# Ten-stage token stack with attention, feed-forward, gated and pooling layers

A Trainium2 kernel in Tile, and a series of changes to it. Each change is traced through the code, then its result is given.

`main_line` runs stages `first` to `last` over 256 tokens held in the two tiles `g.x`, and each stage ends in a normalisation by `b_ln`, `b_rms` or `b_last`. `Sched` steps Python generators against a modelled clock, which decides the order in which instructions are written and the bank tag a thread is handed, and `mm` and `tr` issue to the PE under `manual_schedule(engines=PE_ONLY)`. `Stream` loads weight pieces by DMA and splits each into `hi` on the scalar engine and `lo` on GpSimd or the vector engine. The printed products with weight pieces are each three matmuls (hi·hi, hi·lo, lo·hi) summed in a PSUM bank. The framework derives all semaphores from the reads and writes of the tiles, and a tile gets a slot of its tag's ring at its first write.

## The inputs

The reference program's inputs, by name, type and shape:

~~~text
x: float32 [1, 256, 1024]
hy_w_in: float32 [1, 1024, 3072]
diff_lambda: float32 [1, 4, 64]
diff_subln: float32 [1, 128]
hy_w_out: float32 [1, 1024, 1024]
gla_w_in: float32 [1, 1024, 3088]
gla_w_gate_up: float32 [1, 16, 512]
gla_b_gate: float32 [1, 512]
gla_norm: float32 [1, 256]
gla_w_out: float32 [1, 1024, 1024]
ln_mix_g: float32 [2, 1024]
ln_mix_b: float32 [2, 1024]
ffn_w1: float32 [2, 1024, 4096]
ffn_w2: float32 [2, 4096, 1024]
ln_ffn_g: float32 [2, 1024]
ln_ffn_b: float32 [2, 1024]
mem_2: float32 [1, 256, 1024]
attn_norm_2: float32 [1, 1024]
attn_w_qkv_2: float32 [1, 1024, 1536]
attn_q_gain_2: float32 [1, 64]
attn_k_gain_2: float32 [1, 64]
attn_w_o_2: float32 [1, 1024, 1024]
pool_norm_2: float32 [1, 1024]
pool_w_2: float32 [1, 4, 256, 256]
pool_scale_2: float32 [1, 1024]
xattn_norm_2: float32 [2, 1024]
mem_norm_2: float32 [2, 1024]
xattn_w_q_2: float32 [2, 1024, 1024]
xattn_w_kv_2: float32 [2, 1024, 2048]
xattn_w_o_2: float32 [2, 1024, 1024]
ffn_norm_2: float32 [2, 1024]
ffn_w_up_2: float32 [2, 1024, 5632]
ffn_conv_w_2: float32 [2, 3, 5632]
ffn_conv_b_2: float32 [2, 5632]
ffn_w_down_2: float32 [2, 2816, 1024]
final_norm_2: float32 [1024]
~~~

## The kernel

This version passes the check below. Parts that the changes do not touch are left out, as marked.

~~~python
import math
from contextlib import ExitStack, nullcontext
import numpy as np
import concourse.bass as bass
import concourse.tile as tile
from concourse import mybir
from concourse._compat import with_exitstack
import concourse._compat as _compat
def _quiet(msg, *args, **kwargs):
    pass
_compat.warn_once_per_call_stack = _quiet
_compat.log.warn_once_per_call_stack = _quiet
try:
    bass.log.warn_once_per_call_stack = _quiet
except Exception:
    pass
F32 = mybir.dt.float32
F32R = mybir.dt.float32r
BF = mybir.dt.bfloat16
I32 = mybir.dt.int32
AF = mybir.ActivationFunctionType
OP = mybir.AluOpType
AX = mybir.AxisListType
P = 128
S = 256
D = 1024
KT = D // P
ALPHA = 4 ** 0.25
LN_EPS = 1e-5
EPS = 1e-6
NEG = -1e30
# ... lines 32 to 35 left out
LAG = 4
POOL_REACH = 8
WARM = 14
DELAY = 2
PE_ONLY = {mybir.EngineType.PE}
# ... lines 41 to 43 left out
    def __init__(self):
        self.time = None
class Need:
    def __init__(self, *tags, n=1):
        self.tags, self.n = tags, n
class Sched:
    def __init__(self, banks):
        self.clk = 0.0
        self.threads = []
        self.slots = {k: [0.0] * n for k, n in {**banks, **LIMITS}.items()}
        self.n = 0
    def spawn(self, gen, prio=0):
        self.n += 1
        self.threads.append([prio, self.n, gen, self.clk])
    def set(self, ev, lat):
        ev.time = self.clk + lat
    def take(self, tag):
        sl = self.slots[tag]
        sl.remove(min(sl))
    def free(self, tag, lat):
        self.slots[tag].append(self.clk + lat)
    def _when(self, th):
        w = th[3]
        if isinstance(w, Event):
            return math.inf if w.time is None else w.time
        if isinstance(w, Need):
            best = math.inf
            for tag in w.tags:
                sl = sorted(self.slots[tag])
                if len(sl) >= w.n:
                    best = min(best, sl[w.n - 1])
            return best
        return w
    def _send(self, th):
        w = th[3]
        if isinstance(w, Need):
            for tag in w.tags:
                sl = sorted(self.slots[tag])
                if len(sl) >= w.n and sl[w.n - 1] <= self.clk:
                    return tag
        return None
    def run(self):
        while self.threads:
            ready = [th for th in self.threads if self._when(th) <= self.clk]
            if not ready:
                t = min(self._when(th) for th in self.threads)
                assert t < math.inf, "threads wait for each other"
# ... lines 91 to 98 left out
            if isinstance(w, (Event, Need)):
                th[3] = w
            else:
                th[3] = self.clk + w
def bcast_rows(ap, n):
    return bass.AP(tensor=ap.tensor, offset=ap.offset, ap=[[0, P], [1, n]])
class Stream:
    def __init__(self, g, order, pool, tag, width, bufs_raw, bufs, ahead, lo):
        self.g, self.order, self.pool = g, order, pool
        self.tag, self.width, self.br, self.b, self.ahead, self.lo = tag, width, bufs_raw, bufs, ahead, lo
        self.ready, self.i, self.scaled = [], 0, {}
    def make(self):
        g, nc = self.g, self.g.nc
        if self.i >= len(self.order):
            return
        t, w = self.tag, self.width
        raw = self.pool.tile([P, w], F32, name=f"{t}_raw", tag=f"{t}_raw", bufs=self.br)
        nc.sync.dma_start(raw, self.order[self.i])
        if self.i in self.scaled:
            self.scaled[self.i](raw)
        hi = self.pool.tile([P, w], F32R, name=f"{t}_hi", tag=f"{t}_hi", bufs=self.b)
        lo = self.pool.tile([P, w], F32R, name=f"{t}_lo", tag=f"{t}_lo", bufs=self.b)
        nc.scalar.activation(hi, raw, AF.Copy)
        eng = nc.gpsimd if self.lo[self.i] == "P" else nc.vector
        eng.tensor_tensor(lo, raw, hi, op=OP.subtract)
        self.i += 1
        self.ready.append((hi, lo))
    def get(self):
        while len(self.ready) <= self.ahead and self.i < len(self.order):
            self.make()
        return self.ready.pop(0)
def mm(g, out, a, b, start, stop, shared=False):
    n = 1
    for d in b.shape[1:]:
        n *= d
    rate = {F32: 4.0, F32R: 1.0 if n >= 256 else 4.0, BF: 1.0}[b.dtype]
    g.s.clk += max(n, 64) * rate / 2.4 + 1.5
    with g.tc.manual_schedule(engines=PE_ONLY):
        return g.nc.tensor.matmul(out, lhsT=a, rhs=b, start=start, stop=stop, skip_group_check=shared)
def tr(g, out, in_):
    g.s.clk += 108
    with g.tc.manual_schedule(engines=PE_ONLY):
        return g.nc.tensor.transpose(out, in_, g.ident)
def pt(g, tag):
    g.s.take(tag)
    return bank(g, "f" if tag == "t" and g.memkv is None else "b")
def bank(g, tag):
    return g.ps.tile([P, 512], F32, name=f"p{tag}", tag=tag, bufs={"b": 6, "f": 2}[tag])
def small(g, n, name, kind=""):
    return g.sm.tile([P, n], F32, name=name, tag=f"sm{kind}{n}", bufs=6 if kind else 12)
BANKS = {"acc": 4, "s": 2, "t": 2}
LIMITS = {"heads": 2, "decays": 2, "atts": 1}
EV = 1500
RS_C = 1.8352552276023457e-20
RS_C2 = RS_C * RS_C
def rstd_of(g, v, n, kind=""):
    nc = g.nc
    f = small(g, n, "rsf", kind)
    h = small(g, n, "rsh", kind)
    q = small(g, n, "rsq", kind)
    y = small(g, n, "rsy", kind)
    nc.vector.tensor_scalar(f.bitcast(I32), v.bitcast(I32), -1, 1, op0=OP.bitwise_xor, op1=OP.logical_shift_right)
    if n == 1:
        nc.vector.tensor_scalar(f, f, RS_C, None, op0=OP.mult)
        nc.vector.scalar_tensor_tensor(h, f, v, f, op0=OP.mult, op1=OP.mult)
        nc.vector.tensor_scalar(q, h, 0.375, -1.25, op0=OP.mult, op1=OP.add)
        nc.vector.tensor_scalar(q, q, h, 1.875, op0=OP.mult, op1=OP.add)
        nc.vector.tensor_mul(y, q, f)
        nc.vector.scalar_tensor_tensor(h, y, v, y, op0=OP.mult, op1=OP.mult)
    else:
        nc.vector.tensor_scalar(f, f, RS_C, None, op0=OP.mult)
        nc.vector.tensor_mul(h, f, f)
        nc.vector.tensor_mul(h, h, v)
        nc.vector.tensor_scalar(q, h, 0.375, -1.25, op0=OP.mult, op1=OP.add)
        nc.vector.tensor_mul(q, q, h)
        nc.vector.scalar_tensor_tensor(y, q, 1.875, f, op0=OP.add, op1=OP.mult)
        nc.vector.tensor_mul(h, y, y)
        nc.vector.tensor_mul(h, h, v)
    r = small(g, n, "rsr", kind)
    nc.vector.tensor_scalar(q, h, -0.5, 1.5, op0=OP.mult, op1=OP.add)
    nc.vector.tensor_mul(r, q, y)
    return r
def split_ps(g, hi, lo, ps, scale=None):
    nc = g.nc
    if scale is None:
        nc.scalar.activation(hi, ps, AF.Copy)
        nc.vector.tensor_tensor(lo, ps, hi, op=OP.subtract)
    else:
        nc.scalar.activation(hi, ps, AF.Copy, scale=scale)
        nc.vector.scalar_tensor_tensor(lo, ps, scale, hi, op0=OP.mult, op1=OP.subtract)
def split_sb(g, hi, lo, src):
    nc = g.nc
    nc.scalar.activation(hi, src, AF.Copy)
    nc.vector.tensor_tensor(lo, src, hi, op=OP.subtract)
class Act:
    def __init__(self, g):
        self.hi = g.act.tile([P, KT, S], F32R, name="aT_hi", tag="aT_hi", bufs=2)
        self.lo = g.act.tile([P, KT, S], F32R, name="aT_lo", tag="aT_lo", bufs=2)
        self.ev = [Event(), Event()]
def transpose_in(g, z, tok, xT):
    for q in range(2):
        tag = yield Need("t")
        ps = pt(g, tag)
        for j in range(4):
            k = 4 * q + j
            tr(g, ps[:, j * P:(j + 1) * P], z[:, k * P:(k + 1) * P])
        o = (slice(None), slice(4 * q, 4 * q + 4), slice(tok * P, (tok + 1) * P))
        split_ps(g, xT.hi[o], xT.lo[o], ps.rearrange("p (j t) -> p j t", j=4))
        g.s.free(tag, EV)
        yield 0
    g.s.set(xT.ev[tok], 1300)
def load_gain(g, ap):
    t = g.gb.tile([P, D], F32, name="gainb", tag="gainb", bufs=2)
    g.nc.sync.dma_start(t, bcast_rows(ap, D))
    return t
def halves():
    return [slice(0, 512), slice(512, 1024)]
def behind(g, tok):
    return g.tc.issue_after(g.tail_ins) if tok == 1 else nullcontext()
def ln_ops(g, tok, accs, gain, bias, y):
    nc = g.nc
    x = g.x[tok]
    st = g.sm.tile([P, 2, 6], F32, name="bst", tag="bst", bufs=4)
    mv = small(g, 2, "bmv")
    v = small(g, 1, "bv")
    for h, c in enumerate(halves()):
        nc.vector.scalar_tensor_tensor(y[:, c], x[:, c], ALPHA, accs[h], op0=OP.mult, op1=OP.add)
        nc.vector.bn_stats(st[:, h], y[:, c])
    nc.vector.bn_aggr(mv, st)
    nc.vector.tensor_scalar(v, mv[:, 1:2], LN_EPS, None, op0=OP.add)
    r = rstd_of(g, v, 1)
    for c in halves():
        nc.vector.scalar_tensor_tensor(y[:, c], y[:, c], mv[:, 0:1], gain[:, c], op0=OP.subtract, op1=OP.mult)
    for c in halves():
        g.tail_ins = nc.vector.scalar_tensor_tensor(x[:, c], y[:, c], r, bias[:, c], op0=OP.mult, op1=OP.add).ins
def sum_squares(g, tok, h, ss, junk):
    g.nc.scalar.activation(junk[:, halves()[h]], g.x[tok][:, halves()[h]], AF.Square, scale=1.0 / 32, accum_out=ss[:, h:h + 1])
def rms_ops(g, tok, ss, gain, out):
    nc = g.nc
    v = small(g, 1, "bv")
    nc.vector.tensor_scalar(v, ss[:, 0:1], ss[:, 1:2], EPS, op0=OP.add, op1=OP.add)
    r = rstd_of(g, v, 1)
    for c in halves():
        g.tail_ins = nc.vector.scalar_tensor_tensor(out[:, c], g.x[tok][:, c], r, gain[:, c],
                                                    op0=OP.mult, op1=OP.mult).ins
def pre_rms(g, tok, gain, y):
    nc = g.nc
    for c in halves():
        g.tail_ins = nc.vector.tensor_mul(y[:, c], g.x[tok][:, c], gain[:, c]).ins
    ss = small(g, 2, "ssq")
    junk = g.k4("junk")
    for h in range(2):
        sum_squares(g, tok, h, ss, junk)
    v = small(g, 1, "bv")
    nc.vector.tensor_scalar(v, ss[:, 0:1], ss[:, 1:2], EPS, op0=OP.add, op1=OP.add)
    g.r2[tok] = rstd_of(g, v, 1, "r2")
    return y
def b_ln(g, tok, accs, gain, bias, nxt, gain2=None):
    y = g.k4("y")
    with behind(g, tok):
        ln_ops(g, tok, accs, gain, bias, y)
        src = g.x[tok]
        if gain2 is not None:
            src = pre_rms(g, tok, gain2, y)
    for _ in range(2):
        g.s.free("acc", 2000)
    if nxt is not None:
        yield 4200 if gain2 is None else 5200
        yield from transpose_in(g, src, tok, nxt)
def b_rms(g, tok, accs, gain, nxt, out=None):
    nc = g.nc
    x = g.x[tok]
    y = g.k4("y") if out is None else out
    ss = small(g, 2, "ssq")
    with behind(g, tok):
        for h, c in enumerate(halves()):
            nc.vector.tensor_add(x[:, c], x[:, c], accs[h])
            sum_squares(g, tok, h, ss, y)
        rms_ops(g, tok, ss, gain, y)
    for _ in range(2):
        g.s.free("acc", 2000)
    if isinstance(nxt, list):
        yield 3800
        g.s.set(nxt[tok], 0)
    elif nxt is not None:
        yield 3800
        yield from transpose_in(g, y, tok, nxt)
def b_last(g, tok, accs, gain, store):
    nc = g.nc
    x = g.x[tok]
    y = g.k4("y")
    ss = small(g, 2, "ssq")
    v = small(g, 1, "bv")
    with behind(g, tok):
        for h, c in enumerate(halves()):
            nc.vector.tensor_add(x[:, c], x[:, c], accs[h])
            sum_squares(g, tok, h, ss, y)
            nc.gpsimd.tensor_mul(x[:, c], x[:, c], gain[:, c])
        nc.vector.tensor_scalar(v, ss[:, 0:1], ss[:, 1:2], EPS, op0=OP.add, op1=OP.add)
        r = rstd_of(g, v, 1)
        a, b = halves()
        nc.scalar.activation(y[:, a], x[:, a], AF.Copy, scale=r)
        nc.scalar.dma_start(store[:, a], y[:, a])
        g.tail_ins = nc.vector.tensor_scalar(y[:, b], x[:, b], r, None, op0=OP.mult).ins
        nc.sync.dma_start(store[:, b], y[:, b])
    yield 0
def s_gemm(g, out, xT, piece):
    wh, wl = piece
    for k in range(KT):
        c = slice(k * P, (k + 1) * P)
        mm(g, out, wh[:, c], xT.hi[:, k], k == 0, False)
        mm(g, out, wl[:, c], xT.hi[:, k], False, False)
        mm(g, out, wh[:, c], xT.lo[:, k], False, k == KT - 1)
        if k % 2:
            yield 0
def m_group(g, xT, done):
    pieces = []
    for tok in range(2):
        t = slice(tok * P, (tok + 1) * P)
        yield xT.ev[tok]
        tag = yield Need("acc")
        acc = pt(g, tag)
        for q in range(4):
            if tok == 0:
                pieces.append(g.w.get())
            wh, wl = pieces[q]
            for j in range(2):
                k = 2 * q + j
                c = slice(j * 512, (j + 1) * 512)
                mm(g, acc, xT.hi[:, k, t], wh[:, c], k == 0, False)
                mm(g, acc, xT.hi[:, k, t], wl[:, c], False, False)
                mm(g, acc, xT.lo[:, k, t], wh[:, c], False, k == KT - 1)
                yield 0
        g.s.spawn(done(tok, acc))
        yield 0
def m_ktile(g, accs, lhi, llo, piece, first, last):
    wh, wl = piece
    for h, c in enumerate(halves()):
        mm(g, accs[h], lhi, wh[:, c], first, False)
        mm(g, accs[h], lhi, wl[:, c], False, False)
        mm(g, accs[h], llo, wh[:, c], False, last)
        yield 0
def tail_part(g, accs, tok, tail, first=False):
    t = slice(tok * P, (tok + 1) * P)
    for h, c in enumerate(halves()):
        for i, (hi, lo, (wh, wl)) in enumerate(tail):
            mm(g, accs[h], hi[:, t], wh[:, c], False, False)
            mm(g, accs[h], hi[:, t], wl[:, c], False, False)
            mm(g, accs[h], lo[:, t], wh[:, c], False, i == len(tail) - 1)
            yield 0
def take_accs(g):
    yield Need("acc", n=4)
    return [[pt(g, "acc") for _ in range(2)] for _ in range(2)]
def out_proj(g, aT, ready, finish):
    accs = None
    tail = []
    for k in range(KT):
        yield ready[k]
        if accs is None:
            accs = yield from take_accs(g)
            g.out_started = True
            g.prep()
        piece = g.w.get()
        if k >= KT - LAG:
            tail.append((aT.hi[:, k], aT.lo[:, k], piece))
            continue
        for tok in range(2):
            t = slice(tok * P, (tok + 1) * P)
            yield from m_ktile(g, accs[tok], aT.hi[:, k, t], aT.lo[:, k, t], piece, k == 0, False)
    for tok in range(2):
# ... lines 369 to 371 left out
def ffn_plan(n, ng):
    plan = [("M", 0)]
    j = 0
    for i in range(ng, n):
        plan.append(("U", i))
        if i == ng:
            continue
        for _ in range(2):
            if j <= i - DELAY and j < n - LAG - 2:
                plan.append(("D", j))
                j += 1
    return plan + [("D", i) for i in range(j, n - LAG)]
def ffn(g, n, ng, group, make, finish, mem):
    accs, hs, evs = None, {}, []
    for op, i in ffn_plan(n, ng):
        if op == "M":
            evs = yield from group(hs)
        elif op == "U":
            hs[i] = yield from make(i)
            with_mem(g, mem, i, n)
            if i == n // 2:
                g.prep()
        else:
            if accs is None:
                for ev in evs:
                    yield ev
                accs = yield from take_accs(g)
            piece = g.w.get()
            for tok in range(2):
                t = slice(tok * P, (tok + 1) * P)
                yield from m_ktile(g, accs[tok], hs[i][0][:, t], hs[i][1][:, t], piece, i == 0, False)
    tail = [(*hs[i], g.w.get()) for i in range(n - LAG, n)]
    for tok in range(2):
        yield from tail_part(g, accs[tok], tok, tail)
        g.s.spawn(finish(tok, accs[tok]))
    yield 0
def ffn_order(ups, downs, ng, per):
    n = len(downs)
    out = []
    for op, i in ffn_plan(n, ng):
        out += {"M": ups[0:4], "U": ups[i * per:(i + 1) * per], "D": downs[i:i + 1]}[op]
    return out + list(downs[n - LAG:])
def heads_T(g, src, dsts, tok, n):
# ... lines 415 to 419 left out
    for i, dst in enumerate(dsts):
# ... lines 421 to 424 left out
        elif i == 0:
            nc.scalar.activation(o, p, AF.Copy, scale=g.half[:, 0:1])
        else:
            nc.vector.tensor_scalar(o, p, g.half[:, 1:2], None, op0=OP.mult)
    g.s.free(tag, EV)
def stage_hy(g, xT, finish):
    nc, A, s = g.nc, g.A, g.s
    k4, k2 = g.k4, g.k2
    ch = g.big.tile([P, CH_N], F32, name="c_hy", tag="c", bufs=1)
    nc.sync.dma_start(ch, A["c_hy"])
    neg = g.sm.tile([P, P], BF, name="negm", tag="negm", bufs=1)
    nc.vector.tensor_copy(neg, ch[:, 0:P])
    def tab(off, half, tok):
        c = off + tok * 3 * half
        return ch[:, c:c + half], ch[:, c + half:c + 3 * half]
    lam4 = k2("lam4", F32).rearrange("p (a d) -> p a d", d=64)
    nc.sync.dma_start(lam4[:, 0:4], bcast_rows(A["diff_lambda"], 256).rearrange("p (a d) -> p a d", a=4))
    nc.vector.tensor_tensor(lam4[:, 4:6], lam4[:, 0:4:2], lam4[:, 1:4:2], op=OP.mult)
    lsum = small(g, 2, "lsum")
    nc.vector.tensor_reduce(lsum, lam4[:, 4:6], axis=AX.X, op=OP.add)
    lexp = small(g, 2, "lexp")
    nc.scalar.activation(lexp, lsum, AF.Exp)
    lam = g.sm.tile([P, 1], F32, name="lam")
    lam_init = 0.8 - 0.6 * math.exp(-0.3 * 0)
    nc.vector.tensor_sub(lam, lexp[:, 0:1], lexp[:, 1:2])
    nc.vector.tensor_scalar(lam, lam, lam_init, None, op0=OP.add)
    sub = g.sm.tile([P, 1], F32, name="sub")
    nc.sync.dma_start(sub, A["subln"])
    nc.vector.tensor_scalar(sub, sub, 1.0 - lam_init, None, op0=OP.mult)
    aT = Act(g)
    ready = [Event() for _ in range(KT)]
    Q, EVQ, V = {}, {}, {}
    for name, n in (("dq", 2), ("dk", 1), ("mq", 1), ("mk", 1), ("dv", 0), ("mv", 0)):
        Q[name] = [k4(f"{name}T{i}").rearrange("p (h s) -> p h s", h=4) for i in range(n)]
        EVQ[name] = [Event(), Event()]
        if n == 0:
            V[name] = [k2(f"{name}{t}", F32) for t in range(2)]
    def qk_done(name, off, half):
        nh = 256 // half
        def th(tok, acc):
            cos, sin = tab(off, half, tok)
            ab = k4(name + "ab")
            a, b = ab[:, 0:512], ab[:, 512:1024]
# ... lines 468 to 481 left out
    def v_done(name):
        def th(tok, acc):
            nc.scalar.activation(V[name][tok], acc, AF.Copy)
            s.free("acc", EV)
            s.set(EVQ[name][tok], EV)
            yield 0
        return th
    o = [k2(f"do{t}").rearrange("p (h d) -> p h d", h=4) for t in range(2)]
    left = [4]
    def mask_scores(ps):
        mm(g, ps, g.identb, neg, False, True)
# ... lines 493 to 655 left out
    def make(i):
        tag = yield Need("s")
        ps = pt(g, tag)
        yield from s_gemm(g, ps[:, 0:S], xT, g.w.get())
        r = g.k2("fr", F32).rearrange("p (a s) -> p a s", a=2)
        h = g.k2("fh", F32R).rearrange("p (a s) -> p a s", a=2)
        nc.scalar.activation(r[:, 0], ps[:, 0:S], AF.Relu)
        act = nc.scalar.activation(h[:, 0], r[:, 0], AF.Square)
        nc.vector.tensor_mul(r[:, 1], r[:, 0], r[:, 0])
        g.mark = act.ins, nc.vector.tensor_sub(h[:, 1], r[:, 1], h[:, 0]).ins
        s.free(tag, EV)
        return h[:, 0], h[:, 1]
    yield from ffn(g, N1, 4, group, make, finish, 0)
def pre_gla(g):
    nc, A = g.nc, g.A
    k4, k2 = g.k4, g.k2
    mats = g.big.tile([P, 9, P], F32R, name="gmats", tag="c", bufs=1)
# ... lines 673 to 683 left out
def stage_gla(g, xT, finish):
# ... lines 685 to 702 left out
    def v_done(c):
        def th(tok, acc):
            nc.scalar.activation(v[tok][:, c * 512:(c + 1) * 512], acc, AF.Copy)
            s.free("acc", EV)
            s.set(ev_v[c][tok], EV)
            yield 0
        return th
    def gates():
# ... lines 711 to 714 left out
        for t in range(2):
# ... lines 716 to 727 left out
            yield 0
    def s_tile(i, dst, scale, ev):
        tag = yield Need("s")
        ps = pt(g, tag)
        yield from s_gemm(g, ps[:, 0:S], xT, g.w.get())
        nc.scalar.activation(dst, ps[:, 0:S], AF.Copy, scale=scale)
        s.free(tag, EV)
        if ev is not None:
            s.set(ev, EV)
    def tags():
        return ("s", "t") if g.out_started else ("acc",)
    def head(h):
# ... lines 740 to 745 left out
        for t in range(2):
            E = k4("gE").rearrange("p (l i) -> p l i", l=8)
# ... lines 748 to 776 left out
        for t in range(2):
# ... lines 778 to 795 left out
            at = g.sm.tile([P, P], F32, name="gat", tag="gat", bufs=4)
# ... lines 797 to 801 left out
        ab = g.sm.tile([P, P], F32, name="gab", tag="gab", bufs=2)
# ... lines 803 to 871 left out
def stage_attn(g, xT, finish):
# ... lines 873 to 895 left out
    def head_rms(acc, nh, tok):
        sq = k2("asq", F32)[:, 0:nh * 64]
        nc.scalar.activation(sq, acc, AF.Square, scale=g.r2[tok])
        vv = small(g, nh, "avv")
        nc.vector.tensor_reduce(vv, sq.rearrange("p (h d) -> p h d", d=64), axis=AX.X, op=OP.add)
        nc.vector.tensor_scalar(vv, vv, 1.0 / 64, EPS, op0=OP.mult, op1=OP.add)
        r = g.sm.tile([P, nh], F32, name="arq", tag=f"arq{nh}", bufs=4 if nh == 8 else 1)
        nc.vector.tensor_scalar(r, rstd_of(g, vv, nh), g.r2[tok], None, op0=OP.mult)
        return r
    def kv_done(tok, acc):
        nc.scalar.activation(v[:, tok], acc[:, S:512], AF.Copy, scale=g.r2[tok])
        a = rope(acc[:, 0:S], 4, tabs[:, tok, 1])
        r = head_rms(acc[:, 0:S], 4, tok)
        ah = a.rearrange("p (h d) -> p h d", d=64)
        nc.vector.tensor_tensor(ah, ah, r[:, :, None].to_broadcast([P, 4, 64]), op=OP.mult)
        s.free("acc", 2000)
        yield 5000
        yield from heads_T(g, a, [kT], tok, 2)
        s.set(ev_k[tok], EV)
    rq = {}
    def q_done(i):
        def th(tok, acc):
            a = rope(acc, 8, tabs[:, tok, 0])
            rq[i, tok] = head_rms(acc, 8, tok)
            s.free("acc", 2500)
            yield 3000
            yield from heads_T(g, a, qT[i], tok, 4)
            s.set(ev_q[i][tok], EV)
        return th
# ... lines 925 to 987 left out
class Mem:
    def __init__(self, g, l):
        nc, A = g.nc, g.A
        self.g, self.l, self.n = g, l, 0
        self.hi = g.mem.tile([P, KT, S], F32R, name="mT_hi", tag="mT_hi", bufs=1)
        self.lo = g.mem.tile([P, KT, S], F32R, name="mT_lo", tag="mT_lo", bufs=1)
        kT = g.mem.tile([P, KT, S], F32, name="mkT", tag="mkT", bufs=1)
        v = g.mem.tile([P, 2, D], F32, name="mv", tag="mv", bufs=1)
# ... lines 996 to 1051 left out
    def rest(self):
        clk = self.g.s.clk
        with self.g.tc.high_priority(offset=-1000000):
            while self.n < 12:
                self.step()
        self.g.s.clk = clk
MEM_STEPS = (9, 11)
def with_mem(g, l, i, n):
    if g.memkv is None or l >= g.mem_layers:
        return
    first, last = 8, n - 4
    if i == first - 4:
        g.m = Mem(g, l)
    if first <= i <= last:
        while g.m.n < MEM_STEPS[l] * (i - first + 1) // (last - first + 1):
            g.m.step()
    if i == last:
        g.m.rest()
def stage_xattn(g, l, xT, finish):
# ... lines 1071 to 1077 left out
    def tags():
        return ("t",) if g.out_started else ("t", "acc")
# ... lines 1080 to 1122 left out
    def q_done(tok, acc):
        q = k2("xq", F32)
        nc.scalar.activation(q, acc, AF.Copy, scale=1.0 / 16)
        s.free("acc", 800)
        yield 900
        yield from heads_T(g, q, [qT[0]], tok, 4)
        if tok == 1:
            for h in range(2):
                s.set(ev_q[h], EV)
    yield from m_group(g, xT, q_done)
    for n in range(4, KT):
        tag = yield Need("s")
        ps = pt(g, tag)
        yield from s_gemm(g, ps[:, 0:S], xT, g.w.get())
        nc.scalar.activation(qT[n // 4][:, n % 4], ps[:, 0:S], AF.Copy, scale=1.0 / 16)
        s.free(tag, EV)
        if n % 2:
            s.set(ev_q[n // 2], EV)
    yield from out_proj(g, aT, ready, finish)
def stage_cffn(g, l, xT, finish):
    nc, A, s = g.nc, g.A, g.s
    cw = g.sm.tile([P, 2 * N2, 4], F32, name="convp", tag="convp", bufs=1)
    nc.sync.dma_start(cw, A["conv"][l].rearrange("p (n c) -> p n c", c=4))
    def conv(j, c, ps):
        nc.scalar.activation(c, ps, AF.Identity, bias=cw[:, j, 3:4], scale=cw[:, j, 1:2])
        nc.vector.scalar_tensor_tensor(c[:, 1:S], ps[:, 0:S - 1], cw[:, j, 0:1], c[:, 1:S], op0=OP.mult, op1=OP.add)
        nc.vector.scalar_tensor_tensor(c[:, 0:S - 1], ps[:, 1:S], cw[:, j, 2:3], c[:, 0:S - 1],
                                       op0=OP.mult, op1=OP.add)
    def gate(a, b):
        act = nc.scalar.activation(a, a, AF.Silu)
        g.mark = act.ins, nc.vector.tensor_mul(a, a, b).ins
        h = g.k2("fh", F32R).rearrange("p (a s) -> p a s", a=2)
        split_sb(g, h[:, 0], h[:, 1], a)
        return h[:, 0], h[:, 1]
    def pair():
        c = g.k2("cc", F32).rearrange("p (a s) -> p a s", a=2)
        return c[:, 0], c[:, 1]
    def group(hs):
        ev = [Event()]
        u = []
        def th(tok, acc):
            u.append(g.k2("cu", F32))
            nc.scalar.activation(u[tok], acc, AF.Copy)
            s.free("acc", 800)
# ... lines 1167 to 1184 left out
    def make(i):
        c = pair()
        for e in range(2):
            tag = yield Need("s")
            ps = pt(g, tag)
            yield from s_gemm(g, ps[:, 0:S], xT, g.w.get())
            conv(2 * i + e, c[e], ps[:, 0:S])
            s.free(tag, 2000)
        return gate(*c)
    yield from ffn(g, N2, 2, group, make, finish, l + 1)
def scale_pool(g, scale, e):
    def do(raw):
        w = raw.rearrange("p (g k c) -> p g k c", g=2, k=2)
        v = scale[:, e * 512:(e + 1) * 512].rearrange("p (g c) -> p g c", g=2)
        g.nc.gpsimd.tensor_tensor(w, w, v[:, :, None, :].to_broadcast([P, 2, 2, S]), op=OP.mult)
    return do
def stage_pool(g, z, ev_z, pm, finish):
# ... lines 1202 to 1204 left out
    ps = []
    reach = (slice(0, P + POOL_REACH), slice(P - POOL_REACH, S))
    for t in range(2):
        yield ev_z[t]
        for c in range(KT):
            if t == 0 and c % 2 == 0:
                tag = yield Need("acc", "s")
                ps.append((tag, pt(g, tag)))
            tag, bank_ = ps[c // 2]
            o = bank_[:, (c % 2) * S:(c % 2 + 1) * S]
# ... lines 1215 to 1219 left out
        yield 0
    pieces = [g.w.get() for _ in range(2)]
    for tok in range(2):
        yield Need("acc", n=2)
        accs = [pt(g, "acc") for _ in range(2)]
        t = slice(tok * P, (tok + 1) * P)
        for gr in range(4):
            wh, wl = pieces[gr // 2]
            o = accs[gr // 2][:, (gr % 2) * S:(gr % 2 + 1) * S]
            for k in range(2):
                c = slice(((gr % 2) * 2 + k) * S, ((gr % 2) * 2 + k + 1) * S)
                mm(g, o, aT.hi[:, 2 * gr + k, t], wh[:, c], k == 0, False)
                mm(g, o, aT.hi[:, 2 * gr + k, t], wl[:, c], False, False)
                mm(g, o, aT.lo[:, 2 * gr + k, t], wh[:, c], False, k == 1)
        s.spawn(finish(tok, accs))
        yield 0
def main_line(g, out, first, last):
    nc, tc, A, s = g.nc, g.tc, g.A, g.s
    def scratch(stack, n4, n2):
        pool = stack.enter_context(tc.tile_pool(name="scr", bufs=1, reuse_waits="tile"))
        g.big = pool
        g.k4 = lambda name, dt=F32: pool.tile([P, 1024], dt, name=name, tag="k4", bufs=n4)
        g.k2 = lambda name, dt=F32: pool.tile([P, 512], dt, name=name, tag="k2", bufs=n2)
    st1 = ExitStack()
    if first <= 2:
        scratch(st1, 14, 12)
    xT = Act(g)
    if first == 4:
        g4 = load_gain(g, A["attn_norm_2"])
    for t in range(2):
        src = g.x[t]
        if first == 4:
            src = g.sm.tile([P, D], F32, name=f"z4{t}")
            pre_rms(g, t, g4, src)
        s.spawn(transpose_in(g, src, t, xT))
    g.memkv = None
    g.mem_layers = 2 if last >= 8 else 1 if last >= 5 else 0
    st2 = ExitStack()
    for i in range(first, last + 1):
        if i == max(first, 3):
            st1.close()
            if last >= 5:
                g.mem = st2.enter_context(tc.tile_pool(name="mem", bufs=1, reuse_waits="tile"))
                fo = []
                for ap in mem_order(A, 0) + mem_order(A, 1):
                    fo += [ap[:, 0:512], ap[:, 512:1024]]
                g.fw = Stream(g, fo, g.mem, "fw", 512, 3, 3, 2, "D" * len(fo))
                g.memkv = [None, None]
            scratch(st2, 4, 11)
        nxt = Act(g) if i not in (6, 9) else None
        if i == last and last < 9:
            nxt = None
        c = {}
        if i < 4:
            def prep(i=i, c=c):
                which = "mix" if i % 2 == 0 else "ffn"
                c["gain"] = load_gain(g, A[f"ln_{which}_g"][i // 2])
                c["bias"] = load_gain(g, A[f"ln_{which}_b"][i // 2])
                c["gain2"] = None
                if i == 3 and last > 3:
                    c["gain2"] = g.k4("gain2")
                    nc.sync.dma_start(c["gain2"], bcast_rows(A["attn_norm_2"], D))
                if i < last and i in (1, 3):
                    g.pre = (pre_gla, pre_attn)[i // 2](g)
            def fin(tok, accs, c=c, nxt=nxt):
                return b_ln(g, tok, accs, c["gain"], c["bias"], nxt, c["gain2"])
            g.prep = prep
            yield from (stage_hy, stage_ffn, stage_gla, stage_ffn)[i](g, xT, fin)
        else:
            def prep(i=i, c=c):
                c["gain"] = load_gain(g, {4: A["xattn_norm_2"][0], 5: A["ffn_norm_2"][0], 6: A["pool_norm_2"],
                                          7: A["xattn_norm_2"][1], 8: A["ffn_norm_2"][1], 9: A["final_norm_2"]}[i])
                if i == 6:
                    scale = load_gain(g, A["pool_scale_2"])
                    for e in range(2):
                        g.w.scaled[g.pool_at + e] = scale_pool(g, scale, e)
                    for gi in range(4):
                        pm.append(g.k2(f"pm{gi}").rearrange("p (t s) -> p t s", t=2))
                        nc.sync.dma_start(pm[gi], A["c_pool"][:, gi * 512:(gi + 1) * 512].rearrange(
                            "p (t s) -> p t s", t=2))
            if i == 6:
                zt = [g.k4(f"pz{t}") for t in range(2)]
                ev_z = [Event(), Event()]
                pm = []
            def fin(tok, accs, i=i, c=c, nxt=nxt):
                if i == 6:
                    return b_rms(g, tok, accs, c["gain"], ev_z, out=zt[tok])
                if i == 9:
                    return b_last(g, tok, accs, c["gain"], out[tok * P:(tok + 1) * P])
                return b_rms(g, tok, accs, c["gain"], nxt)
            g.prep = prep
            if i == 4:
# ... lines 1312 to 1315 left out
            elif i in (6, 9):
                yield from stage_cffn(g, (i - 6) // 3, xT, fin)
            else:
                yield from stage_pool(g, zt, ev_z, pm, fin)
        xT = nxt
    yield 20000
    if last < 9:
        for t in range(2):
            nc.sync.dma_start(out[t * P:(t + 1) * P], g.x[t])
    st2.close()
    if first <= 2 and last < 3:
        st1.close()
@with_exitstack
def build(ctx, tc, A, out, first=0, last=9):
# ... lines 1330 to 1334 left out
    def pool(name, space=None):
        kw = {} if space is None else {"space": space}
        return ctx.enter_context(tc.tile_pool(name=name, bufs=1, **kw))
    cp = pool("const")
    g.sm = pool("small")
    g.xp = pool("xp")
    g.gb = pool("gb")
    g.act = pool("act")
    wp = pool("weights")
    g.ps = pool("psum", bass.MemoryType.PSUM)
    order, lo = [], ""
    orders = main_orders(A)
    for i in range(first, last + 1):
        order += orders[i]
        n = len(orders[i])
        if i == 7:
            g.pool_at = len(order) - n
        lo += lo_engines(n)
    lo = "DPD" + lo[3:]
    g.w = Stream(g, order, wp, "w", 1024, 4, 6, 3, lo)
    g.tail_ins = None
    g.r2 = [None, None]
    g.pre = None
    g.ident = cp.tile([P, P], F32, name="ident")
    g.identb = cp.tile([P, P], BF, name="identb")
    g.half = cp.tile([P, 2], F32, name="half")
    nc.sync.dma_start(g.ident, A["c_ident"])
    g.x = [g.xp.tile([P, D], F32, name=f"x{t}") for t in range(2)]
    for c in halves():
        nc.sync.dma_start(g.x[0][:, c], A["x"][0:P, c])
    for _ in range(2):
        g.w.make()
    nc.sync.dma_start(g.x[1], A["x"][P:S])
    for _ in range(2):
        g.w.make()
    nc.vector.tensor_copy(g.identb, g.ident)
    nc.vector.memset(g.half, 0.0)
    nc.vector.memset(g.half[0:64, 0:1], 1.0)
    nc.vector.memset(g.half[64:128, 1:2], 1.0)
    warm = cp.tile([P, P], BF, name="warm")
    nc.gpsimd.memset(warm, 0.0)
    ps = bank(g, "f")
    for _ in range(WARM):
# ... lines 1378 to 1380 left out
CH_DQ = P
CH_DK = CH_DQ + 2 * 3 * 32
CH_MQ = CH_DK + 2 * 3 * 32
CH_MK = CH_MQ + 2 * 3 * 64
CH_N = CH_MK + 2 * 3 * 64
LO_HEAD, LO_MID, LO_TAIL = "PDPPPP", "DPP", "PPPPPDPD"
def lo_engines(n):
    mid = max(n - len(LO_HEAD) - len(LO_TAIL), 0)
    if n > 32:
        m = (LO_MID * mid)[:mid]
    else:
        m = "P" * mid
    return (LO_HEAD + m + LO_TAIL)[-n:]
def main_orders(A):
    def pieces(name, a=0, b=None):
        ap = A[name]
        return [ap[i] for i in range(a, ap.shape[0] if b is None else b)]
    def layer(name, l, n):
        return pieces(name, l * n, (l + 1) * n)
    return [
        pieces("w_hy") + pieces("w_hy_out"),
        ffn_order(layer("w_f1", 0, N1), layer("w_f2", 0, N1), 4, 1),
        pieces("w_gla") + pieces("w_gla_out"),
        ffn_order(layer("w_f1", 1, N1), layer("w_f2", 1, N1), 4, 1),
        pieces("w_qkv") + pieces("w_ao"),
        layer("w_xq", 0, KT) + layer("w_xo", 0, KT),
        ffn_order(layer("w_up", 0, 2 * N2), layer("w_dn", 0, N2), 2, 2),
        pieces("w_pool"),
        layer("w_xq", 1, KT) + layer("w_xo", 1, KT),
        ffn_order(layer("w_up", 1, 2 * N2), layer("w_dn", 1, N2), 2, 2),
    ]
def mem_order(A, l):
    ap = A["w_kv"]
    return [ap[l * 16 + i] for i in range(16)]
def _s_pieces(w):
    n = w.shape[1] // P
    return np.ascontiguousarray(w.reshape(KT, P, n, P).transpose(2, 1, 0, 3)).reshape(n, P, KT * P)
def _m_pieces(w, width):
    n = w.shape[1] // width
    j = 1024 // width
    a = w.reshape(KT // j, j, P, n, width).transpose(3, 0, 2, 1, 4)
    return np.ascontiguousarray(a).reshape(-1, P, 1024)
def _ms_pieces(w):
    return np.concatenate([_m_pieces(w[:, 0:512], 512), _s_pieces(w[:, 512:])], axis=0)
def _rope(dim):
    inv = (1.0 / (np.float32(10000.0) ** (np.arange(0, dim, 2, dtype=np.float32) / np.float32(dim)))).astype(np.float32)
    ang = np.arange(S, dtype=np.float32)[:, None] * inv[None, :]
    return np.cos(ang).astype(np.float32), np.sin(ang).astype(np.float32)
def _tok(a):
    return a.reshape(2, P, -1).transpose(1, 0, 2).reshape(P, -1)
# ... lines 1431 to 1467 left out
def layout(I):
    I = {k: np.asarray(v) for k, v in I.items()}
# ... lines 1470 to 1474 left out
    a["subln"] = I["diff_subln"][0].reshape(P, 1)
    a["w_hy_out"] = I["hy_w_out"][0].reshape(KT, P, D)
    w = I["gla_w_in"][0]
    glow = np.zeros((D, P), np.float32)
# ... lines 1479 to 1487 left out
    a["gla_norm"] = I["gla_norm"][0]
    a["w_gla_out"] = I["gla_w_out"][0].reshape(KT, P, D)
    for n in ("ln_mix_g", "ln_mix_b", "ln_ffn_g", "ln_ffn_b", "xattn_norm_2", "mem_norm_2", "ffn_norm_2"):
        a[n] = I[n]
# ... lines 1492 to 1525 left out
def kernel(**inputs):
# ... lines 1527 to 1531 left out
    for name, a in arrays.items():
        sent[f"in_{name}"] = a
        A[name] = nc.dram_tensor(f"in_{name}", a.shape, mybir.dt.from_np(a.dtype), kind="ExternalInput").ap()
    out = nc.dram_tensor("out", (S, D), F32, kind="ExternalOutput").ap()
# ... lines 1536 to 1540 left out
~~~

## The check

Each version is built for the chip and then run in the instruction-level simulator with its race detector on. The run must end, and the outputs must be finite and agree with the reference within bounds. A version can fail by a data race (a PSUM bank conflict among them), a semaphore race, a deadlock, NaN or inf, wrong values, a read of memory that it has not written, or a refusal by the build. The simulator fills memory that was never written with NaN and refuses most reads of bytes that still belong to an earlier tile. Tile gives a tile its slot at its first write; tiles of one tag take their slots in the order in which the code first writes them, while other ready work may be reordered; a deadlock over slots is found when the kernel is built.

## Change 1, to the kernel above

~~~diff
--- before.py
+++ after.py
@@ -151,7 +151,7 @@
 EV = 1500
 RS_C = 1.8352552276023457e-20
 RS_C2 = RS_C * RS_C
-def rstd_of(g, v, n, kind=""):
+def rstd_of(g, v, n, kind="", minus_2=False):
     nc = g.nc
     f = small(g, n, "rsf", kind)
     h = small(g, n, "rsh", kind)
@@ -175,8 +175,11 @@
         nc.vector.tensor_mul(h, y, y)
         nc.vector.tensor_mul(h, h, v)
     r = small(g, n, "rsr", kind)
-    nc.vector.tensor_scalar(q, h, -0.5, 1.5, op0=OP.mult, op1=OP.add)
-    nc.vector.tensor_mul(r, q, y)
+    if minus_2:
+        nc.vector.tensor_scalar(r, h, -3.0, y, op0=OP.add, op1=OP.mult)
+    else:
+        nc.vector.tensor_scalar(q, h, -0.5, 1.5, op0=OP.mult, op1=OP.add)
+        nc.vector.tensor_mul(r, q, y)
     return r
 def split_ps(g, hi, lo, ps, scale=None):
     nc = g.nc
@@ -207,9 +210,11 @@
         g.s.free(tag, EV)
         yield 0
     g.s.set(xT.ev[tok], 1300)
-def load_gain(g, ap):
+def load_gain(g, ap, scale=None):
     t = g.gb.tile([P, D], F32, name="gainb", tag="gainb", bufs=2)
     g.nc.sync.dma_start(t, bcast_rows(ap, D))
+    if scale is not None:
+        g.nc.gpsimd.tensor_scalar(t, t, scale, None, op0=OP.mult)
     return t
 def halves():
     return [slice(0, 512), slice(512, 1024)]
@@ -226,7 +231,7 @@
         nc.vector.bn_stats(st[:, h], y[:, c])
     nc.vector.bn_aggr(mv, st)
     nc.vector.tensor_scalar(v, mv[:, 1:2], LN_EPS, None, op0=OP.add)
-    r = rstd_of(g, v, 1)
+    r = rstd_of(g, v, 1, minus_2=True)
     for c in halves():
         nc.vector.scalar_tensor_tensor(y[:, c], y[:, c], mv[:, 0:1], gain[:, c], op0=OP.subtract, op1=OP.mult)
     for c in halves():
@@ -237,7 +242,7 @@
     nc = g.nc
     v = small(g, 1, "bv")
     nc.vector.tensor_scalar(v, ss[:, 0:1], ss[:, 1:2], EPS, op0=OP.add, op1=OP.add)
-    r = rstd_of(g, v, 1)
+    r = rstd_of(g, v, 1, minus_2=True)
     for c in halves():
         g.tail_ins = nc.vector.scalar_tensor_tensor(out[:, c], g.x[tok][:, c], r, gain[:, c],
                                                     op0=OP.mult, op1=OP.mult).ins
@@ -295,7 +300,7 @@
             sum_squares(g, tok, h, ss, y)
             nc.gpsimd.tensor_mul(x[:, c], x[:, c], gain[:, c])
         nc.vector.tensor_scalar(v, ss[:, 0:1], ss[:, 1:2], EPS, op0=OP.add, op1=OP.add)
-        r = rstd_of(g, v, 1)
+        r = rstd_of(g, v, 1, minus_2=True)
         a, b = halves()
         nc.scalar.activation(y[:, a], x[:, a], AF.Copy, scale=r)
         nc.scalar.dma_start(store[:, a], y[:, a])
@@ -318,16 +323,18 @@
         yield xT.ev[tok]
         tag = yield Need("acc")
         acc = pt(g, tag)
-        for q in range(4):
+        for half in range(2):
             if tok == 0:
-                pieces.append(g.w.get())
-            wh, wl = pieces[q]
-            for j in range(2):
-                k = 2 * q + j
-                c = slice(j * 512, (j + 1) * 512)
+                pieces += [g.w.get() for _ in range(2)]
+            ks = range(4 * half, 4 * half + 4)
+            for k in ks:
+                (wh, wl), c = pieces[k // 2], slice(k % 2 * 512, (k % 2 + 1) * 512)
                 mm(g, acc, xT.hi[:, k, t], wh[:, c], k == 0, False)
                 mm(g, acc, xT.hi[:, k, t], wl[:, c], False, False)
-                mm(g, acc, xT.lo[:, k, t], wh[:, c], False, k == KT - 1)
+                yield 0
+            for k in ks:
+                c = slice(k % 2 * 512, (k % 2 + 1) * 512)
+                mm(g, acc, xT.lo[:, k, t], pieces[k // 2][0][:, c], False, k == KT - 1)
                 yield 0
         g.s.spawn(done(tok, acc))
         yield 0
@@ -1273,7 +1280,7 @@
         if i < 4:
             def prep(i=i, c=c):
                 which = "mix" if i % 2 == 0 else "ffn"
-                c["gain"] = load_gain(g, A[f"ln_{which}_g"][i // 2])
+                c["gain"] = load_gain(g, A[f"ln_{which}_g"][i // 2], -0.5)
                 c["bias"] = load_gain(g, A[f"ln_{which}_b"][i // 2])
                 c["gain2"] = None
                 if i == 3 and last > 3:
@@ -1288,7 +1295,7 @@
         else:
             def prep(i=i, c=c):
                 c["gain"] = load_gain(g, {4: A["xattn_norm_2"][0], 5: A["ffn_norm_2"][0], 6: A["pool_norm_2"],
-                                          7: A["xattn_norm_2"][1], 8: A["ffn_norm_2"][1], 9: A["final_norm_2"]}[i])
+                                          7: A["xattn_norm_2"][1], 8: A["ffn_norm_2"][1], 9: A["final_norm_2"]}[i], -0.5)
                 if i == 6:
                     scale = load_gain(g, A["pool_scale_2"])
                     for e in range(2):
~~~

The change lets `rstd_of` return minus twice the reciprocal root, loads several gains times -0.5, and regroups the products of `m_group` by halves of `k`. Two things are to be checked: whether every `r` made with `minus_2=True` meets exactly one gain scaled by -0.5, and whether `m_group` still sums every product into `acc` between one first start and one last stop.

The new branch computes `(h - 3) * y` where the old lines compute `(1.5 - 0.5*h) * y`, so `r` is exactly -2 times the reciprocal root. The flag is passed in `ln_ops`, `rms_ops` and `b_last`. Each multiplies by `gain` once and by `r` once, and `ln_ops` adds the unscaled `bias` afterwards. Both `prep` functions load `c["gain"]` with -0.5, and -2 times -0.5 is 1. `gain2`, `g4` and `pool_scale_2` stay unscaled, and `pre_rms` and `head_rms` call `rstd_of` without the flag. The in-place GpSimd multiply is a tracked write between the DMA and the readers.

In `m_group`, `half` 0 covers `k` 0 to 3 and `half` 1 covers 4 to 7. That gives 16 products with `xT.hi` and 8 with `xT.lo`. Only the first matmul has `k == 0` as start, and only the last has `k == KT - 1` as stop. `acc` is 512 fp32 wide, one whole bank. The Trainium skill's page "PSUM — Partial Sum Buffer" says a first-flag matmul clears the bank's written-bits and later ones without it add, so all 24 products are summed. The matmuls up to the last read of a group's first piece read only that group's four pieces, which fit in the six slots of `w_hi` and of `w_lo`, so fetching them in pairs cannot stall the ring.

Verdict: it passes the check.

Result: the version passed the check.

## Change 2, to the kernel above

~~~diff
--- before.py
+++ after.py
@@ -318,16 +318,18 @@
         yield xT.ev[tok]
         tag = yield Need("acc")
         acc = pt(g, tag)
-        for q in range(4):
+        for half in range(2):
             if tok == 0:
-                pieces.append(g.w.get())
-            wh, wl = pieces[q]
-            for j in range(2):
-                k = 2 * q + j
-                c = slice(j * 512, (j + 1) * 512)
+                pieces += [g.w.get() for _ in range(2)]
+            ks = range(4 * half, 4 * half + 4)
+            for k in ks:
+                (wh, wl), c = pieces[k // 2], slice(k % 2 * 512, (k % 2 + 1) * 512)
                 mm(g, acc, xT.hi[:, k, t], wh[:, c], k == 0, False)
                 mm(g, acc, xT.hi[:, k, t], wl[:, c], False, False)
-                mm(g, acc, xT.lo[:, k, t], wh[:, c], False, k == KT - 1)
+                yield 0
+            for k in ks:
+                c = slice(k % 2 * 512, (k % 2 + 1) * 512)
+                mm(g, acc, xT.lo[:, k, t], pieces[k // 2][0][:, c], False, k == KT - 1)
                 yield 0
         g.s.spawn(done(tok, acc))
         yield 0
~~~

The change makes `m_group` fetch weight pieces in pairs and issue the `xT.lo` products of four `k` after their `xT.hi` products. Two things are to be checked: whether the six `w_hi` and `w_lo` slots can be recycled with two `g.w.get()` calls ahead of the matmuls, and whether each `k` meets its own piece and column slice within one start and stop.

`build` calls `g.w.make()` four times, and `get` makes pieces while `len(self.ready) <= self.ahead`, with `ahead` 3, so three pieces stay ahead after each call until the stream runs out. Number a group's pieces 0 to 3. After the fourth `get`, pieces 4, 5 and 6 have been written in code too. The six slots hold 0 to 5, and piece 6 waits for piece 0. Piece 0 is last read by the `xT.lo` product of `k` 1 for `tok` 1. The matmuls on `acc` up to that one read pieces 0 to 3 only, all of which have slots. Piece 6 is therefore not needed to release its own slot, and the ring turns.

`pieces` receives the four pieces in stream order, and both inner loops index `pieces[k // 2]` with columns `k % 2 * 512` onward, the same pair that `q` and `j` named. `half` 0 and 1 together cover `k` 0 to 7. The first matmul alone carries start, through `k == 0`. The lo product of `k` 7 comes last and alone carries stop. `acc` receives the same 24 products, differing only in the order of fp32 additions.

Verdict: it passes the check.

Result: the version passed the check.

## Change 3, on top of change 1

~~~diff
--- before.py
+++ after.py
@@ -300,7 +300,7 @@
             sum_squares(g, tok, h, ss, y)
             nc.gpsimd.tensor_mul(x[:, c], x[:, c], gain[:, c])
         nc.vector.tensor_scalar(v, ss[:, 0:1], ss[:, 1:2], EPS, op0=OP.add, op1=OP.add)
-        r = rstd_of(g, v, 1, minus_2=True)
+        r = rstd_of(g, v, 1)
         a, b = halves()
         nc.scalar.activation(y[:, a], x[:, a], AF.Copy, scale=r)
         nc.scalar.dma_start(store[:, a], y[:, a])
~~~

The change makes `b_last` call `rstd_of` without `minus_2`, while the rest of the scaled-gain version stays. Two things are to be checked: whether `r` times the gain already multiplied into `x` in `b_last` equals the reciprocal root times `final_norm_2`, and whether both halves of `y` receive that same factor before their stores to `out`.

For stage 9, `prep` loads `A["final_norm_2"]` through `load_gain` with -0.5, so `gain` holds -0.5 times the norm weight `w`. In `b_last`, `sum_squares` is written before `nc.gpsimd.tensor_mul(x[:, c], x[:, c], gain[:, c])` and reads the unscaled `x`, so `v` is right. After the multiply, `x` holds `-0.5 * x * w`. `rstd_of(g, v, 1)` now takes its `else` branch and returns `(1.5 - 0.5*h) * y`, the plain reciprocal root. The product is -0.5 times the wanted value, because the -2 that would meet the -0.5 is absent.

The first half of `y` is written by the scalar `activation` with `scale=r`, and the second by `nc.vector.tensor_scalar(y[:, b], x[:, b], r, ...)`. Both use the same `r`, and both stores read `y` after its write, so ordering is sound and the two halves agree with each other.

Stage 9 is the last, `store` is a slice of `out`, and nothing rescales it. For both tokens' tiles, every element of `out` is stored with its sign flipped and at half its size.

Verdict: it gives wrong values.

Result: the version gave wrong values.

~~~text
output 0 (1, 256, 1024): relative error 1.500e+00 (under 2e-2 is asked for); farthest at (0, 25, 519): -2.482483148574829 for 4.9646782875061035
~~~

## Change 4, on top of change 1

~~~diff
--- before.py
+++ after.py
@@ -242,7 +242,7 @@
     nc = g.nc
     v = small(g, 1, "bv")
     nc.vector.tensor_scalar(v, ss[:, 0:1], ss[:, 1:2], EPS, op0=OP.add, op1=OP.add)
-    r = rstd_of(g, v, 1, minus_2=True)
+    r = rstd_of(g, v, 1)
     for c in halves():
         g.tail_ins = nc.vector.scalar_tensor_tensor(out[:, c], g.x[tok][:, c], r, gain[:, c],
                                                     op0=OP.mult, op1=OP.mult).ins
~~~

The change makes `rms_ops` call `rstd_of` without `minus_2`, while the other callers and the gain loads stay as they are. Two things are to be checked: whether `r` times `gain` in `rms_ops` equals the reciprocal root times the original norm weight, and whether the `out` that `transpose_in` and `stage_pool` read has the sign and size those stages need.

`rms_ops` multiplies `g.x[tok]` by `r` and by `gain`. `gain` is `c["gain"]` from the second `prep`, loaded with -0.5, and `rstd_of(g, v, 1)` without the flag returns the plain reciprocal root. The product is -0.5 times root times weight, where it has to be 1 times that. `b_rms` calls `rms_ops` for stages 4 to 8, so the fault enters in five stages. `ln_ops` and `b_last` still pair -2 with -0.5 and are right.

`b_rms` hands `out` to `transpose_in`, which writes it into the next `xT`, and for stage 6 into `zt`, which `stage_pool` takes. All of these are flipped in sign and halved. In `stage_cffn`, `s_gemm` on such an `xT` yields -0.5 times the `ps` that a right norm of the same `x` would give. `conv` then adds the unscaled bias `cw[:, j, 3:4]`, and `gate` applies `AF.Silu`, which undoes neither a sign nor a factor.

The resulting `accs` are added to the residual by `nc.vector.tensor_add(x[:, c], x[:, c], accs[h])`, while `x` at that point carries no such factor. `b_last` can divide out only a common size, so wrong sums reach `out`.

Verdict: it gives wrong values.

Result: the version gave wrong values.

~~~text
output 0 (1, 256, 1024): relative error 1.259e+00 (under 2e-2 is asked for); farthest at (0, 227, 727): 1.6080230474472046 for -4.9381103515625
~~~

## Change 5, on top of change 1

~~~diff
--- before.py
+++ after.py
@@ -1280,7 +1280,7 @@
         if i < 4:
             def prep(i=i, c=c):
                 which = "mix" if i % 2 == 0 else "ffn"
-                c["gain"] = load_gain(g, A[f"ln_{which}_g"][i // 2], -0.5)
+                c["gain"] = load_gain(g, A[f"ln_{which}_g"][i // 2])
                 c["bias"] = load_gain(g, A[f"ln_{which}_b"][i // 2])
                 c["gain2"] = None
                 if i == 3 and last > 3:
~~~

The change loads the layer-norm gain of the first four stages without the -0.5 factor and leaves the other loads and `rstd_of` calls alone. Two things are to be checked: whether the product of `gain` and `r` in `ln_ops` equals the original gain times the reciprocal root, and whether the gains still loaded with -0.5 reach only consumers whose `r` uses `minus_2=True`.

`ln_ops` calls `rstd_of(g, v, 1, minus_2=True)`, whose branch returns `(h - 3) * y`, -2 times the reciprocal root. The first `prep` now loads `A[f"ln_{which}_g"]` with `scale` None, so `gain` is the plain weight. The last line of `ln_ops` gives `x` as -2 times the normalised, weighted value plus an unscaled `bias`. The wanted factor is 1. This holds for stages 0 to 3 and both values of `tok`.

The second `prep` still loads with -0.5. For stages 4 to 8 that gain reaches `rms_ops`, and for stage 9 `b_last`; both use `minus_2=True`, so -2 times -0.5 is 1 there. `gain2`, `bias` and `pool_scale_2` meet no such `r`. These consumers hold.

In stages 0 to 2 the broken `x` is the tile that `transpose_in` turns into the next `xT`, and the residual in the next `ln_ops`. In the feed-forward `make`, `AF.Relu` then clips entries of the wrong sign. Stage 3's `x` is carried on as the residual to which later stages add `accs`. The final norm removes a size but neither a flipped sign nor a wrong mixture, so `out` is wrong.

Verdict: it gives wrong values.

Result: the version gave wrong values.

~~~text
output 0 (1, 256, 1024): relative error 1.405e+00 (under 2e-2 is asked for); farthest at (0, 198, 992): 4.690648555755615 for -2.2249903678894043
~~~
